# A change to a kernel

A Trainium2 kernel in raw Bass. Each change is traced through the code before it is run; then its result is given, and at the end why.

## The inputs

From the reference program:

~~~python
D_MODEL = 1024
BATCH = 1
SEQ = 1024
DEPTH = 2
DEC_BATCH = 8
DEC_SEQ = 8
PAST_LEN = 8192
PAGE_SIZE = 128
N_EVEN = (DEPTH + 1) // 2
N_ODD = DEPTH // 2
HG_HEADS = 4
HG_KDIM = 128
HG_VDIM = D_MODEL // 2 // HG_HEADS
HG_QDIM = HG_HEADS * HG_KDIM
HG_WIDTH = HG_HEADS * HG_VDIM
MLA_HEADS = 4
QK_NOPE = 128
QK_ROPE = 64
V_HEAD = 128
Q_LORA = 384
KV_LORA = 256
LAT_DIM = KV_LORA + QK_ROPE
MLA_WIDTH = MLA_HEADS * V_HEAD
MLA_SCALE = (QK_NOPE + QK_ROPE) ** -0.5
ROPE_THETA = 10000.0
Q_BLOCK = 128
NEG_BIG = -1e30
TINY = 1e-30
GLA_HEADS = 4
GLA_KEY = D_MODEL // 2
GLA_VAL = D_MODEL
GLA_HK = GLA_KEY // GLA_HEADS
GLA_HV = GLA_VAL // GLA_HEADS
GATE_RANK = 16
GATE_TAU = 16.0
D_FF = 4 * D_MODEL
CHUNK = 64
EPS = 1e-6
EVEN_SPLIT = [HG_QDIM, HG_QDIM, HG_WIDTH, HG_WIDTH, Q_LORA, KV_LORA, QK_ROPE]
EVEN_COLS = sum(EVEN_SPLIT)
ODD_SPLIT = [GLA_KEY, GLA_KEY, GLA_VAL, GLA_VAL, GATE_RANK]
ODD_COLS = sum(ODD_SPLIT)
kernel_name = 'hybrid_hgrn2_mla_gla_decode_step'
~~~

The reference program's inputs, by name, type and shape:

~~~text
x_prompt: float32 [1, 1024, 1024]
x_sample: float32 [8, 8, 1024]
cache_mla: float32 [1, 640, 128, 320]
state_hgrn: float32 [1, 8, 4, 128, 128]
state_gla: float32 [1, 8, 4, 128, 256]
page_table: int32 [8, 64]
norm_mix: float32 [2, 1024]
norm_mlp: float32 [2, 1024]
norm_final: float32 [1024]
w_in_even: float32 [1, 1024, 2752]
lower_bounds: float32 [1, 512]
hgrn_norm: float32 [1, 128]
q_norm: float32 [1, 384]
w_uq: float32 [1, 384, 768]
kv_norm: float32 [1, 256]
w_uk: float32 [1, 4, 256, 128]
w_uv: float32 [1, 4, 256, 128]
w_out_even: float32 [1, 1024, 1024]
w_in_odd: float32 [1, 1024, 3088]
w_alpha2: float32 [1, 16, 512]
b_alpha: float32 [1, 512]
gla_norm: float32 [1, 256]
w_out_odd: float32 [1, 1024, 1024]
w_up: float32 [2, 1024, 4096]
w_down: float32 [2, 4096, 1024]
~~~

## The kernel

This version passes the check below. Parts that the changes do not touch are left out, as marked.

~~~python
import math
from contextlib import ExitStack
import numpy as np
import concourse.bass as bass
from concourse import mybir
F32 = mybir.dt.float32
F32R = mybir.dt.float32r
I32 = mybir.dt.int32
ACT = mybir.ActivationFunctionType
ALU = mybir.AluOpType
AX = mybir.AxisListType
P = 128
D = 1024
KD = D // P
SEQ = 1024
NB, TS = 8, 8
NS = NB * TS
T = SEQ + NS
HEADS = 4
# ... lines 20 to 33 left out
LEVELS = [1, 2, 4, 8, 16, 32, 64]
# ... lines 35 to 60 left out
    def sem(self, name):
        self.sems.append(self.nc.alloc_semaphore(f"{self.name}_{name}"))
        return self.sems[-1]
# ... lines 64 to 67 left out
    def block(self):
        return self.stack.enter_context(self.nc.Block())
# ... lines 70 to 101 stand in the diff
    return pe.matmul(out, w_lo, x_hi, start=False, stop=last, skip_group_check=onto)
def keep_running(pe, K, bank, count):
# ... lines 104 to 108 left out
def load_stage(nc, K, following, second):
    with Stage(nc, "load", K.used) as s:
# ... lines 111 to 117 left out
        def _(sp):
            load_following(sp, K, following, K.first_in)
            fetch(sp, 1)
            sp.dma_start(K.acc[:, 0:KD * P].rearrange("p (k n) -> p k n", n=P), second).then_inc(K.second_in, 16)
# ... lines 122 to 134 left out
def store_stage(nc, K):
    with Stage(nc, "store", K.used) as s:
# ... lines 137 to 141 left out
        turned, squared, rooted, inverted, normed = (s.sem(n) for n in ("turned", "squared", "rooted", "inverted", "normed"))
# ... lines 143 to 149 left out
        def _(pe):
            for tile in range(TILES):
                if tile >= 4:
                    pe.wait_ge(normed, tile - 3)
# ... lines 154 to 169 left out
        def _(dve):
            dve.wait_ge(weight_in, 16)
            for tile in range(TILES):
# ... lines 173 to 178 left out
                dve.scalar_tensor_tensor(out=y[0:n, tile % 4, :], in0=tp[tile % 4][0:n], scalar=rstd[0:n, tile:tile + 1],
                                         in1=weight[0:n, :], op0=ALU.mult, op1=ALU.mult).then_inc(normed, 1)
        @block.sync
        def _(sp):
            sp.dma_start(weight[:], K.norm_final.rearrange("(a d) -> a d", a=1).broadcast_to([P, D])).then_inc(weight_in, 16)
            for tile in range(TILES):
                sp.wait_ge(normed, tile + 1)
# ... lines 186 to 246 left out
class FirstWeights:
# ... lines 248 to 250 left out
    def half(self, i):
        return [v[:, i * 512:(i + 1) * 512] for v in self.views]
# ... lines 253 to 281 left out
    for step in range(KD + LAG):
# ... lines 283 to 301 left out
def mlp_stage(nc, K, name, norm, w_up, w_down, following):
    PAIRS, HALF = FF // (2 * P), T // 2
    C = HALF // 2
    N = len(PRODUCTS)
    at = {p: n for n, p in enumerate(PRODUCTS)}
# ... lines 307 to 317 left out
    STEPS = STEPS_UP + len(DOWN)
# ... lines 319 to 325 left out
    with Stage(nc, name, K.used) as s:
# ... lines 327 to 335 left out
        X = [s.ps(f"X{i}", [P, 2, 512]) for i in range(2)]
        Y, Z = s.ps("Y", [P, 2, 512]), s.ps("Z", [P, 2, 512])
# ... lines 338 to 424 left out
        FIRST_FORMS = {1: (0, 0), 2: (1, 0), 3: (1, 1), B12: (0, 1)}
# ... lines 426 to 493 left out
        def _(act):
# ... lines 495 to 518 left out
            def x_high(p):
                n = place[p]
                for kt in range(4):
                    if p in FIRST_FORMS:
                        odd, half = FIRST_FORMS[p]
# ... lines 524 to 686 left out
        def _(dve):
# ... lines 688 to 691 left out
            def x_low(p):
                n = place[p]
                for kt in range(4):
                    dve.wait_ge(xhi_done, 4 * HIGHS.index(p) + kt + 1)
                    if p in FIRST_FORMS:
                        odd, half = FIRST_FORMS[p]
# ... lines 698 to 703 left out
            def plain_out(m, n):
                part = PARTS[n]
                bank, b, half = {"11": (X[0], b11, 0), "21": (Y, b21, 0), "12": (Z, b12, 1), "22": (X[1], b22, 1)}[part]
# ... lines 707 to 723 left out
            def c_relu(m, p):
                b, half, n = {2: (b11, 0, 0), 7: (b22, 1, 1), 3: (b12, 1, 2)}[p]
# ... lines 726 to 756 left out
            def down_add(v, p):
                i = step_down[v, p]
                g = v % GROUPS
                bank, k, half = {1: (X[v % 2], 0, 0), 2: (Y, 0, 0), 6: (X[v % 2], 0, 1), 5: (Z, 1, 1), 7: (X[v % 2], 1, 1),
# ... lines 761 to 944 left out
def even_stage(nc, K, M):
# ... lines 946 to 949 left out
    at = {name: g for g, name in enumerate(GROUPS)}
# ... lines 951 to 956 left out
    with Stage(nc, "even", K.used) as s:
# ... lines 958 to 960 left out
        bank = [[s.ps(f"bank{i}{c}", [P, 512]) for c in range(NC)] for i in range(2)]
# ... lines 962 to 978 left out
        first = FirstWeights(s, K.first, *(v[:, 0].rearrange("p k n -> p (k n)") for v in (w_hi, w_lo)), hi_done, lo_done)
        s.take_over([K.const_in, K.first_in, K.second_in, *K.x_in])
        second = K.acc[:, 0:KD * P].rearrange("p (k n) -> p k n", n=P)
# ... lines 982 to 1168 left out
def latent_stage(nc, K, M):
# ... lines 1170 to 1183 left out
    at = {name: n for n, (name, _) in enumerate(USES)}
# ... lines 1185 to 1189 left out
    with Stage(nc, "latent", K.used) as s:
# ... lines 1191 to 1207 left out
        def wait_filled(eng, name):
            eng.wait_ge(filled, at[name] + 1)
        def wait_read(eng, name):
            eng.wait_ge(read_dve if USES[at[name]][1] == "D" else read_act, read_at[name])
        def pairs(ap):
# ... lines 1213 to 1230 left out
        def _(pe):
# ... lines 1232 to 1241 left out
            def queries(g):
# ... lines 1243 to 1406 left out
    if step in M.TWICE:
# ... lines 1408 to 1423 left out
        S = [s.ps(f"S{i}", [P, SEQ]) for i in range(2)]
# ... lines 1425 to 1431 left out
        M.levels = K.first[:].bitcast(I32).rearrange("p (l t) -> p l t", l=len(LEVELS) + 1)
# ... lines 1433 to 1598 left out
def even_mix_stage(nc, K, M, following):
    Q = HEADS * TS
    GR, BL = 4, 4
    STEPS = NB * PAGES // (GR * BL)
# ... lines 1603 to 1608 left out
        return 5 if step in M.TWICE else 8
# ... lines 1610 to 1615 left out
    C = SEQ // P
    L, LS, UC = len(LEVELS) + 1, 4, 4
    SLOTS = 2 * STEPS // HEADS
    LEAD = 4
# ... lines 1620 to 1639 left out
        for step in range(STEPS):
# ... lines 1641 to 1648 left out
    at = {name: n for n, (name, _) in enumerate(USES)}
# ... lines 1650 to 1655 left out
    def sigmoids_at(step):
        return any(2 * step + LEAD - SLOTS * h == 14 for h in range(HEADS))
    with Stage(nc, "mix", K.used) as s:
        lat = s.sb("lat", [P, RING - M.AHEAD, ROWF])
        keys = s.sb("keys", [P, 3 * 5 * 256])
# ... lines 1661 to 1668 left out
        hq, logf, hk, hb, soft, q_dec = (K.xT[:, i, :] for i in (M.HQ, M.LOGF, M.HK, M.HB, 4, 5))
        x = [K.xT[:, 6, :], K.xT[:, 7, :]]
        gate_sig, ho = x
        dec = s.sb("dec", [P, 2, T])
        sq, rstd = dec[:, 0, :], dec[:, 1, :]
# ... lines 1674 to 1679 stand in the diff
        levels, starts, own = M.levels, K.acc, s.sb("own", [NS, NB])
        M.kd_more, M.kd_more_in = s.sb("kd_more", [P, 4, LAT]), s.sem("kd_more_in")
        last_dec = s.sb("last_dec", [P, C + NB])
# ... lines 1683 to 1688 stand in the diff
        mask_in, table_in = s.sem("mask_in"), s.sem("table_in")
        kd_in = M.kd_in
# ... lines 1691 to 1705 left out
            "q_silu", "q_ready", "logged", "clamped", "b_made", "k_diff", "expb_out", "k_decay"))
        q_dec_made, k_dec_made, diffed, decayed, x_made, paired, a_out = (s.sem(n) for n in (
# ... lines 1708 to 1714 stand in the diff
            return slice(base + h * P, base + (h + 1) * P)
        def half(ap, m, second):
            n = ap.shape[-1]
            return ap.rearrange("p (n m) -> p n m", m=2 * m)[:, :, m:2 * m] if second else \
                ap.rearrange("p (n m) -> p n m", m=2 * m)[:, :, 0:m]
        def width(n):
            return T if n + 1 < LS else SEQ
# ... lines 1722 to 1743 left out
        def _(sp):
# ... lines 1745 to 1750 left out
            def store_o(h):
                sp.wait_ge(final, h + 1)
# ... lines 1753 to 1763 left out
            def output_gate(h):
                if h:
                    sp.wait_ge(final, h)
                sp.dma_start(gate[:], K.z[row(Z_G, h), :]).then_inc(gate_in, 16)
            def next_query(h):
                sp.wait_ge(x_made, 7 * h + 7)
                sp.wait_ge(paired, L * h + 1)
# ... lines 1771 to 1808 left out
            sp.wait_ge(a_out, L * HEADS)
            load_following(sp, K, following, following_in)
            sp.wait_ge(x_made, 7 * HEADS)
            sp.wait_ge(paired, L * HEADS)
# ... lines 1813 to 1827 left out
        def _(pool):
# ... lines 1829 to 1840 left out
            def difference(h, n):
# ... lines 1842 to 1845 left out
                if n == 1 and h:
                    pool.wait_ge(normed, h)
                if n >= 2:
                    pool.wait_ge(x_made, 7 * h + n - 1)
                w, d = width(n), LEVELS[n]
                blocks = hb[:, 0:w].rearrange("p (n m) -> p n m", m=2 * d)
                pool.tensor_tensor(dec[:, n % 2, 0:w].rearrange("p (n m) -> p n m", m=2 * d), blocks,
                                   blocks[:, :, d - 1:d].broadcast_to([P, w // (2 * d), 2 * d]),
                                   ALU.subtract).then_inc(diffed, 1)
            def own_values(h):
                pool.wait_ge(*emptied(("v", h, 2)))
                if h:
# ... lines 1858 to 1863 stand in the diff
            def slot(n):
                for h in range(HEADS):
                    own_slot = n + LEAD - SLOTS * h
# ... lines 1867 to 1869 left out
                        difference(h, own_slot - 4)
# ... lines 1871 to 1876 stand in the diff
                pool.wait_ge(M.o_stored[i], 16 * HEADS // 2)
# ... lines 1878 to 1880 left out
            for n in range(-2 - LEAD, 0):
# ... lines 1882 to 1889 left out
        def _(pe):
# ... lines 1891 to 1906 left out
            def score(step):
# ... lines 1908 to 1915 left out
                def part(odd, c, j, rows):
# ... lines 1917 to 1927 left out
                    return pe.matmul(out, q[rows, f, b, :], keys[rows, col:col + 256], start=first, stop=last)
                for j in range(GR):
                    part(0, 2, j, slice(0, ROPE))
                for j in range(GR):
                    part(1, 2 if j in turned_groups(M, step) else 0, j, slice(ROPE, P))
# ... lines 1933 to 1945 left out
            def value(step):
# ... lines 1947 to 1951 left out
                for h in range(HEADS):
                    if 2 * (step + 1) == SLOTS * h + 16 - LEAD:
# ... lines 1954 to 1959 stand in the diff
                        end = pe.matmul(O[j * Q:(j + 1) * Q, 0:KV_LORA], pT[:, place[r], j * Q:(j + 1) * Q],
# ... lines 1961 to 1970 left out
            def level(h, li):
                if li == 0:
# ... lines 1973 to 1975 left out
                        pe.wait_ge(h_o_out, h)
# ... lines 1977 to 1991 stand in the diff
                b = bank(("U", h, n))
# ... lines 1993 to 1996 left out
                                    start=True, stop=True)
# ... lines 1998 to 2003 stand in the diff
                    end = pe.matmul(HB[:, c, :], v_tok[:, c, :], a[:, c, :], start=True, stop=(c == 0))
                    if c:
                        end = pe.matmul(HB[:, c, :], state[:, c - 1, :], q_dec[:, c * P:(c + 1) * P], start=False, stop=True)
                end.then_inc(h_valued, 1)
                pe.wait_ge(s0_in, 16 * h + 16)
                pe.wait_ge(gathered, (SLOTS * h + 14 - LEAD) // 2)
                pe.matmul(o_sample, v_tok[0:NS, C, :], a[0:NS, C, 0:NS], start=True, stop=False)
                for bi in range(NB):
                    t = slice(bi * TS, (bi + 1) * TS)
                    end = pe.matmul(o_sample[:, t], s0[:, bi, :], q_dec[:, SEQ + bi * TS:SEQ + (bi + 1) * TS], start=False,
                                    stop=(bi == NB - 1))
                end.then_inc(h_valued, 1)
# ... lines 2016 to 2058 left out
            for step in range(STEPS):
                later = step + 1 < STEPS
# ... lines 2061 to 2076 left out
        def _(act):
            def copy_keys(step, u):
# ... lines 2079 to 2082 left out
                act.activation(keys[:, u * 512:u * 512 + w], bank_of(("k", step, u))[:, 0:w], ACT.Copy).then_inc(read_act, 1)
# ... lines 2084 to 2100 left out
            def sigmoids(h):
                if h:
                    act.wait_ge(f_in, 16 * h)
                if h:
                    act.wait_ge(x_made, 7 * h)
                    act.wait_ge(k_dec_made, h)
                    act.wait_ge(paired, L * (h - 1) + 1)
# ... lines 2108 to 2114 left out
            def gate_sigmoid(h):
                act.wait_ge(gate_in, 16 * h + 16)
                act.wait_ge(paired, L * h + L)
# ... lines 2118 to 2121 left out
            def decay_forms(h):
                if h:
                    act.wait_ge(b_made, h)
                    act.wait_ge(h_valued, 2 * h)
# ... lines 2126 to 2129 left out
            def decays(h, n):
# ... lines 2131 to 2133 left out
                act.activation(half(d, LEVELS[n], True), half(d, LEVELS[n], True), ACT.Exp).then_inc(decayed, 1)
# ... lines 2135 to 2143 left out
            def copy_values(h):
                if h:
                    act.wait_ge(h_valued, 2 * h)
# ... lines 2147 to 2165 left out
            def root(h):
                act.wait_ge(*emptied(("m", h, NC - 1)))
                act.activation(rstd, rstd, ACT.Exp, scale=-0.5).then_inc(rstd_out, 1)
# ... lines 2169 to 2217 left out
            for step in range(STEPS):
                later = step + 1 < STEPS
# ... lines 2220 to 2225 left out
                early = 4 if sigmoids_at(step) else 2
# ... lines 2227 to 2236 left out
        def _(dve):
            def copy_keys(step, u):
# ... lines 2239 to 2242 left out
                dve.tensor_copy(keys[:, u * 512:u * 512 + w], bank_of(("k", step, u))[:, 0:w]).then_inc(read_dve, 1)
# ... lines 2244 to 2281 left out
            def to_chunk_end(h):
# ... lines 2283 to 2285 left out
                for t0, t1, w in ((0, SEQ, P), (SEQ, T, TS)):
                    bl = hb[:, t0:t1].rearrange("p (n m) -> p n m", m=w)
                    end = dve.tensor_tensor(soft[:, t0:t1].rearrange("p (n m) -> p n m", m=w),
                                            bl[:, :, w - 1:w].broadcast_to([P, (t1 - t0) // w, w]), bl, ALU.subtract)
                end.then_inc(k_diff, 1)
            def decayed_queries(h):
# ... lines 2292 to 2295 left out
                dve.tensor_copy(last_dec[:, C:C + NB], q_dec[:, SEQ + TS - 1:T:TS]).then_inc(last_made, 1)
                dve.wait_ge(last_made, h + 1)
# ... lines 2298 to 2303 left out
            def scale(h, n):
                d, w, z = LEVELS[n], width(n), n % 2
                dve.wait_ge(decayed, 7 * h + n + 1)
                if n == 0 and h:
                    dve.wait_ge(gate_made, h)
                if n == 1 and h:
                    dve.wait_ge(ho_stored, 16 * h)
                if n >= 2:
                    dve.wait_ge(paired, L * h + n)
                dve.tensor_tensor(half(x[z][:, 0:w], d, False), half(dec[:, z, 0:w], d, False),
                                  half(hk[:, 0:w], d, False), ALU.mult)
                dve.tensor_tensor(half(x[z][:, 0:w], d, True), half(dec[:, z, 0:w], d, True),
                                  half(hq[:, 0:w], d, True), ALU.mult).then_inc(x_made, 1)
            def keep(h, li):
                dve.wait_ge(paired, L * h + li + 1)
# ... lines 2319 to 2335 stand in the diff
                if li == 0:
                    dve.copy_predicated(a[0:NS, C, 0:NS], levels[0:NS, 0, 0:NS], pair[0]).then_inc(a_out, 1)
                    return
                d = LEVELS[li - 1]
                dve.copy_predicated(half(a[0:NS, C, 0:NS], d, True), half(levels[0:NS, li, 0:NS], d, True),
                                    half(pair[li % 2], d, True)).then_inc(a_out, 1)
            def states(h, n):
                dve.wait_ge(*filled(("U", h, n)))
                b = bank_of(("U", h, n))
                if n == 0 and h:
                    dve.wait_ge(state_stored, 16 * h)
                    dve.wait_ge(h_valued, 2 * h)
# ... lines 2348 to 2356 left out
            def sample_states(h):
                dve.wait_ge(h_valued, 2 * h + 2)
# ... lines 2359 to 2367 left out
            def normalise(h):
                dve.wait_ge(rstd_out, h + 1)
                dve.wait_ge(h_o_out, h + 1)
                dve.scalar_tensor_tensor(out=ho, in0=ho, scalar=w_norm[:, 0:1], in1=rstd, op0=ALU.mult, op1=ALU.mult
                                         ).then_inc(normed, 1)
            def apply_gate(h):
                dve.wait_ge(gate_made, h + 1)
                dve.wait_ge(normed, h + 1)
                dve.tensor_tensor(ho, ho, gate[:], ALU.mult).then_inc(final, 1)
# ... lines 2377 to 2449 left out
            for step in range(STEPS):
                later = step + 1 < STEPS
# ... lines 2452 to 2466 left out
def odd_stage(nc, K, G, following):
# ... lines 2468 to 2473 left out
    at = {name: g for g, name in enumerate(GROUPS)}
# ... lines 2475 to 2480 left out
    LS = 4
# ... lines 2482 to 2500 left out
    with Stage(nc, "odd", K.used) as s:
# ... lines 2502 to 2504 left out
        bank = [[s.ps(f"bank{i}{c}", [P, 512]) for c in range(NC)] for i in range(2)]
# ... lines 2506 to 2524 left out
        diffed, decayed, form_made, last_made, scan_in = (s.sem(n) for n in (
# ... lines 2526 to 2528 left out
        first = FirstWeights(s, K.first, *(v[:, 0].rearrange("p k n -> p (k n)") for v in (w_hi, w_lo)), hi_done, lo_done)
        block = s.block()
        wv = K.w_in_odd[0].rearrange("(k p) n -> p k n", p=P)
        def half(ap, m, second):
            return ap.rearrange("p (n m) -> p n m", m=2 * m)[:, :, m:2 * m] if second else \
                ap.rearrange("p (n m) -> p n m", m=2 * m)[:, :, 0:m]
# ... lines 2535 to 2652 left out
        def _(dve):
# ... lines 2654 to 2694 left out
            def scale(h, n):
# ... lines 2696 to 2711 left out
                dve.tensor_tensor(half(d, m, True), half(d, m, True), half(q[:, 0:w], m, True), ALU.mult).then_inc(form_made, 1)
# ... lines 2713 to 2720 left out
        def _(pool):
            s.clear_used()
            def split(g):
                i = g % 2
                if g == GATE:
                    pool.wait_ge(raw_in[i], 16 * (g // 2 + i))
                    pool.tensor_tensor(w_gate[:, :, 0:GATE_RANK], raw[i][:, :, 0:GATE_RANK],
                                       K.norms[:, 2, :].unsqueeze(2).broadcast_to([P, KD, GATE_RANK]), ALU.mult).then_inc(lo_done, 1)
# ... lines 2729 to 2802 left out
def gla_stage(nc, K, G):
    VC = 2
    V = VC * P
    C = SEQ // P
    L, LS = len(LEVELS) + 1, 4
# ... lines 2808 to 2810 left out
    UC = 512 // V
    SLOTS = L
# ... lines 2813 to 2824 left out
    def banks_in_order():
        uses = []
        for p in range(HEADS + 1):
            for i in range(SLOTS):
# ... lines 2829 to 2832 left out
                if p and i == sample_slot(p):
                    uses.append((("os", p - 1, 0), "A"))
# ... lines 2835 to 2845 left out
    at = {name: n for n, (name, _) in enumerate(USES)}
# ... lines 2847 to 2851 left out
    with Stage(nc, "gla", K.used) as s:
        f = G.f
        v, early_gate = s.sb("v", [P, VC, T]), s.sb("gate", [P, VC, T])
        k_dec, q_dec = s.sb("k_dec", [P, T]), s.sb("q_dec", [P, T + QW - TS])
        o_turned = s.sb("o_turned", [P, 2, V])
# ... lines 2857 to 2867 stand in the diff
        norm_in, cleared, own4_made = s.sem("norm_in"), s.sem("cleared"), s.sem("own4_made")
        k_in, v_in, q_in, gate_in, s0_in = (s.sem(n) for n in ("k_in", "v_in", "q_in", "gate_in", "s0_in"))
# ... lines 2870 to 2876 stand in the diff
        block = s.block()
        def half(ap, m, second):
            return ap.rearrange("p (n m) -> p n m", m=2 * m)[:, :, m:2 * m] if second else \
                ap.rearrange("p (n m) -> p n m", m=2 * m)[:, :, 0:m]
# ... lines 2881 to 2888 left out
        def wait_filled(eng, name):
            eng.wait_ge(filled, at[name] + 1)
# ... lines 2891 to 2898 left out
        def rows(base, h, width=P):
            return slice(base + h * width, base + (h + 1) * width)
        @block.sync
        def _(sp):
            def load_item(h, i):
                n = ITEMS * h + i
                before_h, before = divmod(n - FB, ITEMS)
                sp.wait_ge(paired, L * before_h + max(before - 1, 0) + 1)
# ... lines 2907 to 2919 left out
            def load_queries(h):
                if h:
                    sp.wait_ge(filled, at["os", h - 1, 0] + 1)
                sp.dma_start(q_dec[:, 0:T], K.forms[h, Q_DEC, :, :]).then_inc(q_in, 16)
            def load_gate(h):
                if h + 1 == HEADS:
                    sp.wait_ge(paired, L * HEADS)
                elif h:
                    sp.wait_ge(final, VC * h)
# ... lines 2929 to 2959 left out
        def _(pool):
# ... lines 2961 to 2967 left out
            def own_values(h):
# ... lines 2969 to 2972 left out
                else:
                    for sem, value in zip(G.z_out, G.z_stored):
# ... lines 2975 to 2980 stand in the diff
                sq = sq_of(h)
# ... lines 2982 to 2988 left out
            for p in range(HEADS + 1):
# ... lines 2990 to 2995 stand in the diff
                        store_s0(p - 1)
# ... lines 2997 to 3003 left out
        def _(pe):
# ... lines 3005 to 3008 left out
            def level(h, li):
                if li == 0:
                    wait_item(pe, h, 0)
                    wait_item(pe, h, 1)
                    first, second = item(h, 0), item(h, 1)
# ... lines 3014 to 3023 stand in the diff
                pe.wait_ge(k_in, 16 * h + 16)
# ... lines 3025 to 3050 left out
            def values(h, part):
# ... lines 3052 to 3057 stand in the diff
                    out, of = b[:, n * P:(n + 1) * P], slice(vc * P, (vc + 1) * P)
# ... lines 3059 to 3074 left out
            def sample_values(h):
                b = bank(("os", h, 0))
                pe.wait_ge(a_out, L * h + L)
                wait_read(pe, ("oq", h, 0))
                own_rows = K.ident[:].rearrange("p (j n) -> p j n", n=QW)[:, :, 0:TS]
                for vc in range(VC):
                    out, of = b[:, vc * NS:(vc + 1) * NS], slice(vc * P, (vc + 1) * P)
# ... lines 3082 to 3120 left out
        def _(act):
            def value_out(h, part):
# ... lines 3123 to 3127 left out
                if part == 0 and 2 <= h < HEADS - 1:
                    act.wait_ge(final, VC * (h - 1))
                act.activation(o_of(h)[:, vc, t], b[:], ACT.Copy).then_inc(o_read, 1)
                act.activation(sq_of(h)[:, vc, t], b[:], ACT.Square).then_inc(read_act, 1)
            def sample_out(h):
                b = bank_of(("os", h, 0))[:, 0:VC * NS].rearrange("p (c t) -> p c t", c=VC)
                wait_filled(act, ("os", h, 0))
                if h == HEADS - 1:
                    act.wait_ge(paired, L * HEADS)
                act.activation(o_of(h)[:, :, SEQ:T], b, ACT.Copy)
                act.activation(sq_of(h)[:, :, SEQ:T], b, ACT.Square).then_inc(read_act, 1)
                wait_read(act, ("os", h, 0))
# ... lines 3140 to 3151 left out
            def copy_values(h):
                if h:
                    wait_filled(act, ("os", h - 1, 0))
# ... lines 3155 to 3163 left out
            def gate_silu(h):
                act.wait_ge(*((last_gate_in, 16) if h + 1 == HEADS else (gate_in, 16 * h + 16)))
                act.activation(gate_of(h)[:], gate_of(h)[:], ACT.Silu).then_inc(gate_made, 1)
            def roots(h):
                if h:
                    act.wait_ge(normed, VC * h)
# ... lines 3170 to 3174 left out
                act.activation(rstd[:], rstd[:], ACT.Exp, scale=-0.5).then_inc(rstd_out, 1)
            def queries_out(h):
                wait_filled(act, ("oq", h, 0))
                if h:
                    wait_filled(act, ("os", h - 1, 0))
                act.activation(o_turned[:].rearrange("p m v -> p (m v)"), bank_of(("oq", h, 0))[:], ACT.Copy).then_inc(read_act, 1)
            for p in range(HEADS + 1):
                for i in range(SLOTS):
# ... lines 3183 to 3194 left out
                    if 0 < p < HEADS and i == 7:
                        roots(p - 1)
        @block.vector
        def _(dve):
            def keep(h, li):
                dve.wait_ge(paired, L * h + li + 1)
                a_h = a[:, h % 2, :, :]
                if li == 0:
                    if h >= 2:
# ... lines 3204 to 3215 stand in the diff
                end.then_inc(a_out, 1)
            def states(h, groups):
# ... lines 3218 to 3234 left out
            def sample_states(h):
                wait_filled(dve, ("os", h, 0))
# ... lines 3237 to 3247 left out
            def normalise(h):
                dve.wait_ge(rstd_out, h + 1)
                dve.wait_ge(o_read, 5 * h + 5)
                dve.wait_ge(norm_in, 16)
                for c in range(VC):
                    dve.scalar_tensor_tensor(out=o_of(h)[:, c, :], in0=o_of(h)[:, c, :], scalar=w_norm[:, c:c + 1],
                                             in1=rstd[:], op0=ALU.mult, op1=ALU.mult).then_inc(normed, 1)
            def apply_gate(h):
                dve.wait_ge(gate_made, h + 1)
                for c in range(VC):
                    dve.wait_ge(normed, VC * h + c + 1)
                    dve.tensor_tensor(K.xT[:, VC * h + c, :], o_of(h)[:, c, :], gate_of(h)[:, c, :], ALU.mult).then_inc(final, 1)
# ... lines 3260 to 3277 left out
def even_out_stage(nc, K, M, following):
# ... lines 3279 to 3284 left out
    with Stage(nc, "evenout", K.used) as s:
# ... lines 3286 to 3294 left out
        bank = [[s.ps(f"bank{i}{c}", [P, 512]) for c in range(NC)] for i in range(2)]
# ... lines 3296 to 3304 left out
        first = FirstWeights(s, K.first, *(v[:, 0].rearrange("p k n -> p (k n)") for v in (w_hi, w_lo)), hi_done, lo_done)
# ... lines 3306 to 3432 left out
        def _(pe):
# ... lines 3434 to 3439 left out
            def early(g, k):
# ... lines 3441 to 3508 left out
def odd_out_stage(nc, K, G, following):
    N, VC, LAST = KD, 2, 6
    V = VC * P
    with Stage(nc, "oddout", K.used) as s:
# ... lines 3513 to 3515 left out
        bank = [[s.ps(f"bank{i}{c}", [P, 512]) for c in range(NC)] for i in range(2)]
# ... lines 3517 to 3522 left out
        o_summed, mean_made, logged, rstd_out, normed, final = (s.sem(n) for n in (
            "o_summed", "mean_made", "logged", "rstd_out", "normed", "final"))
        first = FirstWeights(s, K.first, *(v[:, 0].rearrange("p k n -> p (k n)") for v in (w_hi, w_lo)), hi_done, lo_done)
# ... lines 3526 to 3590 left out
        def _(dve):
# ... lines 3592 to 3594 left out
            def normalise(c):
                dve.scalar_tensor_tensor(out=o[:, c, :], in0=o[:, c, :], scalar=G.w_norm[:, c:c + 1],
                                         in1=G.rstd[:], op0=ALU.mult, op1=ALU.mult).then_inc(normed, 1)
            def gate(c):
                dve.wait_ge(normed, c + 1)
                dve.tensor_tensor(K.xT[:, LAST + c, :], o[:, c, :], G.last_gate[:, c, :], ALU.mult).then_inc(final, 1)
# ... lines 3601 to 3608 left out
            dve.wait_ge(rstd_out, 1)
# ... lines 3610 to 3668 left out
        def keep(on, name, shape, dt=F32):
# ... lines 3670 to 3674 left out
        M.HQ, M.LOGF, M.HK, M.HB, M.SIG = 0, 1, 2, 3, 6
# ... lines 3676 to 3694 left out
def second_mixer(nc, K, between, following):
    with ExitStack() as stack:
# ... lines 3697 to 3702 left out
        L = len(LEVELS) + 1
        G.levels = G.starts[:, 0:L * P].bitcast(I32).rearrange("p (l t) -> p l t", l=L)
# ... lines 3705 to 3717 left out
        K.first, K.acc = keep("first", [P, KD * P]), keep("acc", [P, T])
# ... lines 3719 to 3730 left out
def constants():
# ... lines 3732 to 3741 left out
    causal = np.where(t <= s, 0, NEG).astype(f)
    tok, row = np.arange(NS), np.arange(HEADS * TS)
# ... lines 3744 to 3749 stand in the diff
    return dict(c_ident=np.eye(P, dtype=f), c_cos=cos, c_sin=sin, c_rot=rot, c_causal=causal,
                c_newmask=np.where(seen, 0, NEG).astype(f), c_levels=np.stack(pairs, 1).astype(np.int32),
# ... lines 3752 to 3808 left out
~~~

## The check

Each version is built for the chip and then run in the instruction-level simulator with its race detector on. The run must end, and the outputs must be finite and agree with the reference within bounds. A version can fail by a data race, a semaphore race, a deadlock, NaN or inf, wrong values, a read of memory that it has not written, or a refusal by the build. The simulator fills memory that was never written with NaN and refuses most reads of bytes that still belong to an earlier tile.

## Change 1, to the kernel above

~~~diff
--- before.py
+++ after.py
@@ -70,32 +70,36 @@
 def r32(ap):
     return ap.bitcast(F32)
 HALVES = [slice(0, P // 2), slice(P // 2, P)]
-def pair_products(pe, HB, first, second, widest):
+def level_banks(HB):
+    flat = HB.rearrange("p c t -> p (c t)")
+    return [flat[:, i * 512:(i + 1) * 512].rearrange("p (c t) -> p c t", t=P // 2) for i in range(2)]
+def pair_products(pe, bank, first, second, li):
     for c in range(SEQ // P):
-        if widest:
+        if li == len(LEVELS):
             keys, queries = (slice(c * P + b.start, c * P + b.stop) for b in HALVES)
-            end = pe.matmul(HB[HALVES[0], c, HALVES[1]], first[:, keys], second[:, queries], start=True, stop=True)
+            end = pe.matmul(bank[HALVES[0], c, :], first[:, keys], second[:, queries], start=True, stop=True)
         else:
             for b in HALVES:
                 t = slice(c * P + b.start, c * P + b.stop)
-                end = pe.matmul(HB[b, c, b], first[:, t], second[:, t], start=True, stop=True)
+                end = pe.matmul(bank[b, c, :], first[:, t], second[:, t], start=True, stop=True)
     return end
-def keep_pairs(dve, a, levels, HB, li):
+def keep_pairs(dve, a, narrow, levels, bank, li):
     C = SEQ // P
     if li == 0:
-        for b in HALVES:
-            end = dve.copy_predicated(a[b, 0:C, b], levels[b, 0:1, b].broadcast_to([P // 2, C, P // 2]), HB[b, :, b])
-        return end
+        return dve.copy_predicated(narrow, levels[:, 0:1, HALVES[0]].broadcast_to([P, C, P // 2]), bank)
     if li == len(LEVELS):
-        return dve.tensor_copy(a[HALVES[0], 0:C, HALVES[1]], HB[HALVES[0], :, HALVES[1]])
+        return dve.tensor_copy(a[HALVES[0], 0:C, HALVES[1]], bank[HALVES[0]])
     d = LEVELS[li - 1]
     n = P // 2 // (2 * d)
     def later(ap):
         return ap.rearrange("p c (n m) -> p c n m", m=2 * d)[:, :, :, d:2 * d]
-    for b in HALVES:
-        end = dve.copy_predicated(later(a[b, 0:C, b]), later(levels[b, li:li + 1, b]).broadcast_to([P // 2, C, n, d]),
-                                  later(HB[b, :, b]))
-    return end
+    return dve.copy_predicated(later(narrow), later(levels[:, li:li + 1, HALVES[0]]).broadcast_to([P, C, n, d]),
+                               later(bank))
+def spread_pairs(pool, narrow, a, spread, h):
+    early, late = HALVES
+    pool.tensor_copy(a[late, 0:SEQ // P, late], narrow[late]).then_inc(spread, 1)
+    pool.wait_ge(spread, 2 * h + 1)
+    pool.memset(narrow[late], 0.0).then_inc(spread, 1)
 def mm3(pe, out, w_hi, w_lo, x_hi, x_lo, first, last, onto=False):
     pe.matmul(out, w_hi, x_hi, start=first, stop=False, skip_group_check=onto)
     pe.matmul(out, w_hi, x_lo, start=False, stop=False, skip_group_check=onto)
@@ -1674,6 +1678,7 @@
         values, gate = s.sb("values", [P, T]), s.sb("gate", [P, T])
         k_tok, v_tok = s.sb("k_tok", [P, C + 1, P]), s.sb("v_tok", [P, C + 1, P])
         a = s.sb("a", [P, C + 1, P])
+        narrow = a[:, 0:C, HALVES[0]]
         state, s0 = s.sb("state", [P, C, P]), s.sb("s0", [P, NB, P])
         v_own = s.sb("v_own", [NS, NB, P])
         pages = nc.alloc_sbuf_tensor_at("mix_pages", [P, NB * P], I32, offset=nc.sbuf_base - 4 * NB * P)[NS:NS + 1, 0:NB * PAGES]
@@ -1683,6 +1688,7 @@
         w_norm, lb = s.sb("w_norm", [P, 1]), M.lb
         KB = [s.ps(f"KB{i}", [P, 512]) for i in range(KT)]
         S, O, HB = s.ps("S", [P, 2, 512]), s.ps("O", [P, 512]), s.ps("HB", [P, C, P])
+        level_bank = level_banks(HB)
         S_both = S[:, :, 0:256]
         pair = [O[0:NS, 256:256 + NS], O[0:NS, 256 + NS:256 + 2 * NS]]
         o_sample = O[:, 256 + 2 * NS:256 + 3 * NS]
@@ -1708,7 +1714,7 @@
             "q_dec_made", "k_dec_made", "diffed", "decayed", "x_made", "paired", "a_out"))
         s_made, h_valued, h_o_out, rstd_out, own_made, us_out = (s.sem(n) for n in (
             "s_made", "h_valued", "h_o_out", "rstd_out", "own_made", "us_out"))
-        gate_made, normed, final, last_made = (s.sem(n) for n in ("gate_made", "normed", "final", "last_made"))
+        gate_made, normed, final, last_made, spread = (s.sem(n) for n in ("gate_made", "normed", "final", "last_made", "spread"))
         s.take_over(M.o_stored)
         block = s.block()
         def row(base, h):
@@ -1858,6 +1864,11 @@
                     pool.wait_ge(*filled(("S", h - 1, 1)))
                 pool.tensor_tensor(v_own[:], v_tok[0:NS, C:C + 1, :].broadcast_to([NS, NB, P]),
                                    own[:].unsqueeze(2).broadcast_to([NS, NB, P]), ALU.mult).then_inc(own_made, 1)
+            def spread_out(h):
+                pool.wait_ge(a_out, L * h + L - 1)
+                if h:
+                    pool.wait_ge(h_valued, 2 * h)
+                spread_pairs(pool, narrow, a, spread, h)
             def gate_silu(h):
                 pool.wait_ge(gate_sigged, h + 1)
                 pool.tensor_tensor(gate[:], gate[:], gate_sig, ALU.mult).then_inc(gate_made, 1)
@@ -1871,6 +1882,7 @@
                     if own_slot == 11:
                         own_values(h)
                     if own_slot == 14:
+                        spread_out(h)
                         gate_silu(h)
             fetch(1)
             for i in range(2):
@@ -1954,6 +1966,8 @@
                         pe.wait_ge(h_o_out, h + 1)
                     if h and 2 * (step + 1) == SLOTS * h + 4 - LEAD:
                         pe.wait_ge(a_out, L * h + 1)
+                    if 2 * (step + 1) == SLOTS * h + 10 - LEAD:
+                        pe.wait_ge(a_out, L * h + LS)
                 for r in range(BL):
                     for j in range(GR):
                         row = r * (KV_LORA if j in turned_groups(M, step) else LAT)
@@ -1977,15 +1991,16 @@
                     first, second = hk, hq
                 else:
                     pe.wait_ge(x_made, 7 * h + li)
-                    pe.wait_ge(a_out, L * h + li)
+                    if L * h + li > 1:
+                        pe.wait_ge(a_out, L * h + li - 1)
                     first = second = x[(li - 1) % 2]
-                for c in range(C):
-                    t = slice(c * P, (c + 1) * P)
-                    end = pe.matmul(HB[:, c, :], first[:, t], second[:, t], start=True, stop=True)
+                end = pair_products(pe, level_bank[li % 2], first, second, li)
                 if li < LS:
                     before = SLOTS * h - LEAD - 1 + (6 + li if li else first_level_at(h))
                     if before // 2:
                         pe.wait_ge(gathered, before // 2)
+                    if li:
+                        pe.wait_ge(a_out, L * h + li)
                     end = pe.matmul(pair[li % 2], first[:, SEQ:T], second[:, SEQ:T], start=True, stop=True)
                 end.then_inc(paired, 1)
             def chunk_states(h, n):
@@ -1998,6 +2013,7 @@
                 end.then_inc(turned, 1)
             def head_values(h):
                 pe.wait_ge(a_out, L * h + L)
+                pe.wait_ge(spread, 2 * h + 2)
                 pe.wait_ge(s_made, C * h + C)
                 pe.wait_ge(q_dec_made, h + 1)
                 for c in range(C):
@@ -2319,17 +2335,11 @@
                 if li == 0:
                     if h:
                         dve.wait_ge(h_valued, 2 * h)
-                    for g in range(2):
-                        dve.copy_predicated(a[:, 4 * g:4 * g + 4, :], levels[:, 0:1, :].broadcast_to([P, 4, P]),
-                                            HB[:, 4 * g:4 * g + 4, :])
+                        dve.wait_ge(spread, 2 * h)
+                    keep_pairs(dve, a, narrow, levels, level_bank[0], 0)
                     return
-                d = LEVELS[li - 1]
-                n = P // (2 * d)
                 dve.wait_ge(a_out, L * h + li)
-                end = dve.copy_predicated(
-                    a[:, 0:C, :].rearrange("p c (n m) -> p c n m", m=2 * d)[:, :, :, d:2 * d],
-                    half(levels[:, li, :], d, True).unsqueeze(1).broadcast_to([P, C, n, d]),
-                    HB[:].rearrange("p c (n m) -> p c n m", m=2 * d)[:, :, :, d:2 * d])
+                end = keep_pairs(dve, a, narrow, levels, level_bank[li % 2], li)
                 if li >= LS:
                     end.then_inc(a_out, 1)
             def keep_pair(h, li):
@@ -2857,11 +2867,13 @@
         early_o, early_sq, rstd = s.sb("o", [P, 2, VC, T]), s.sb("sq", [P, VC, T]), G.rstd
         k_tok, v_tok = s.sb("k_tok", [P, C + 1, P]), s.sb("v_tok", [P, C + 1, V])
         a = s.sb("a", [P, 2, C + 1, P])
+        narrow = [a[:, i, 0:C, HALVES[0]] for i in range(2)]
         state, s0 = s.sb("state", [P, C, V]), s.sb("s0", [P, 2, NB, V])
         v_own = s.sb("v_own", [NS, 4, V])
         levels, own, last_dec = G.levels, G.own, G.last_dec
         own4, w_norm = s.sb("own4", [NS, 4]), G.w_norm
         HB, PB = s.ps("HB", [P, C, P]), s.ps("PB", [P, 512])
+        level_bank = level_banks(HB)
         ring = [s.ps(f"R{i}", [P, 512]) for i in range(RB)]
         pair = [PB[0:NS, 0:NS], PB[0:NS, NS:2 * NS]]
         f_in = [s.sem(f"f_in{i}") for i in range(FB)]
@@ -2870,7 +2882,7 @@
         filled, read_act, read_dve = s.sem("filled"), s.sem("read_act"), s.sem("read_dve")
         paired, a_out, s_made, o_read, o_summed, own_made, us_made = (s.sem(n) for n in (
             "paired", "a_out", "s_made", "o_read", "o_summed", "own_made", "us_made"))
-        rstd_out, gate_made, normed, final = (s.sem(n) for n in ("rstd_out", "gate_made", "normed", "final"))
+        rstd_out, gate_made, normed, final, spread = (s.sem(n) for n in ("rstd_out", "gate_made", "normed", "final", "spread"))
         state_stored = s.sem("state_stored")
         s0_stored, last_gate_in = [s.sem(f"s0_stored{i}") for i in range(2)], s.sem("last_gate_in")
         s.take_over(G.z_out)
@@ -2975,6 +2987,11 @@
                         pool.wait_ge(sem, value)
                 pool.tensor_tensor(v_own[:], v_tok[0:NS, C:C + 1, :].broadcast_to([NS, 4, V]),
                                    own4[:].unsqueeze(2).broadcast_to([NS, 4, V]), ALU.mult).then_inc(own_made, 1)
+            def spread_out(h):
+                pool.wait_ge(a_out, L * h + L - 1)
+                if h >= 2:
+                    wait_filled(pool, ("os", h - 2, 0))
+                spread_pairs(pool, narrow[h % 2], a[:, h % 2], spread, h)
             def sum_squares(h):
                 pool.wait_ge(o_read, 5 * h + 5)
                 wait_read(pool, ("o", h, 3))
@@ -2990,6 +3007,8 @@
                 for i in range(SLOTS):
                     if 0 < p < HEADS and i == 5:
                         sum_squares(p - 1)
+                    if p < HEADS and i == L - 1:
+                        spread_out(p)
                     if p < HEADS and i == min(slot_of("v", p) + 1, SLOTS - 1):
                         own_values(p)
                     if p and i == update_slot(p) + (2 if p < HEADS else 0):
@@ -3014,10 +3033,12 @@
                 else:
                     wait_item(pe, h, li + 1)
                     first = second = item(h, li + 1)
-                if L * h + li:
-                    pe.wait_ge(a_out, L * h + li)
-                end = pair_products(pe, HB, first, second, li == L - 1)
+                if L * h + li > 1:
+                    pe.wait_ge(a_out, L * h + li - 1)
+                end = pair_products(pe, level_bank[li % 2], first, second, li)
                 if li < LS:
+                    if L * h + li:
+                        pe.wait_ge(a_out, L * h + li)
                     end = pe.matmul(pair[li % 2], first[:, SEQ:T], second[:, SEQ:T], start=True, stop=True)
                 end.then_inc(paired, 1)
             def turn_keys(h):
@@ -3052,6 +3073,7 @@
                 vc, side = part // 2, part % 2
                 b = bank(("o", h, part))
                 pe.wait_ge(a_out, L * h + L)
+                pe.wait_ge(spread, 2 * h + 2)
                 pe.wait_ge(q_in, 16 * h + 16)
                 for n in range(4):
                     c = 4 * side + n
@@ -3204,12 +3226,14 @@
                         wait_filled(dve, ("os", h - 2, 0))
                     else:
                         dve.wait_ge(cleared, h + 1)
-                    keep_pairs(dve, a_h, levels, HB, 0)
+                    if h >= 2:
+                        dve.wait_ge(spread, 2 * h - 2)
+                    keep_pairs(dve, a_h, narrow[h % 2], levels, level_bank[0], 0)
                     dve.copy_predicated(a_h[0:NS, C, 0:NS], levels[0:NS, 0, 0:NS], pair[0]).then_inc(a_out, 1)
                     return
                 d = LEVELS[li - 1]
                 dve.wait_ge(a_out, L * h + li)
-                end = keep_pairs(dve, a_h, levels, HB, li)
+                end = keep_pairs(dve, a_h, narrow[h % 2], levels, level_bank[li % 2], li)
                 if li < LS:
                     end = dve.copy_predicated(half(a_h[0:NS, C, 0:NS], d, True), half(levels[0:NS, li, 0:NS], d, True),
                                               half(pair[li % 2], d, True))
@@ -3744,6 +3768,8 @@
     seen = ((tok[None, None, :] // TS == np.arange(NB)[None, :, None])
             & (tok[None, None, :] % TS <= (row % TS)[:, None, None]))
     pairs = [s == t] + [(s // (2 * m) == t // (2 * m)) & (s % (2 * m) < m) & (t % (2 * m) >= m) for m in LEVELS]
+    for level in pairs[:-1]:
+        level[P // 2:, :P // 2] = level[P // 2:, P // 2:]
     starts = np.ones((P, T), f)
     starts[:, 0:SEQ:P] = 0
     starts[:, SEQ::TS] = 0
~~~

### Trace

1. The hunks in order.
- `level_banks` views HB `[P, 8, 128]` as two `[P, 8, 64]` areas of 512 fp32. `pair_products` and `keep_pairs` use one of them per level. `spread_pairs` is new Pool work on `a`.
- mix: `narrow = a[:, 0:C, 0:64]`, `level_bank`, semaphore `spread`, `spread_out(h)` at own slot 14, and a new wait in `value`.
- mix `level`: the `a_out` wait drops by one level, and a second wait stands before the `pair` matmul. `head_values` waits on `spread`, and `keep` is rewritten.
- gla: two `narrow` views, `level_bank`, `spread`, `spread_out` at slot 7, the same change of waits in `level`, a wait in `values`, and waits in `keep`.
- `constants`: rows 64-127, columns 0-63 of levels 0 to 6 copy columns 64-127.

2. Shapes. HB holds 8·128·4 = 4096 bytes per partition, two banks. `flat[:, i*512:(i+1)*512]` is 2 KiB, one bank. Below level 7, each c writes `bank[b, c, :]`, 64 rows by 64 columns, for b = 0-63 and 64-127, so all 128 partitions are written. At level 7 (`li == len(LEVELS)`, bank 1) only rows 0-63 are written, with keys 0-63 against queries 64-127, and `dve.tensor_copy(a[HALVES[0], 0:C, HALVES[1]], bank[HALVES[0]])` reads only those rows. No unwritten PSUM is read. Every matmul has start and stop set, so cleared accumulate bits in the bank harm nothing.

3. Masks. A late diagonal block now sits in columns 0-63 of partitions 64-127. Is its mask there? `level[P // 2:, :P // 2] = level[P // 2:, P // 2:]` puts it there for levels 0 to 6; the regions are disjoint, and `pairs[:-1]` omits level 7, which no longer uses a mask. The sample pairs read `levels[0:NS, ...]` with NS = 64, rows the edit leaves alone. For d = 32, n = 64//64 = 1; for d = 1, n = 32. The mask `[P, 1, n, d]` broadcasts to `[P, 8, n, d]`, matching `later(narrow)` and `later(bank)`. Each DVE instruction has one PSUM input, and its operands start at partition 0.

4. Final content of `a`. Early/early is written in place and early/late by level 7. Late/late is copied by Pool, and late/early is zeroed by `pool.memset(narrow[late], 0.0)`. Can stale values survive into the next head? Narrow late is zero before each head, first from the initial clear and then from the memset. In gla that clear is guarded by `cleared`; in mix the clearing lines are left out, but the old masked writes also left unmasked entries to be zero for the 128x128 read in `head_values`. The copy moves the whole 64x64 block, so masked entries of late/late become zero as well. The values agree.

5. Pool ordering. `spread_out(h)` waits `a_out >= 8h+7`, so levels 0 to 6 have been kept. Level 7's keep may run beside it, but writes partitions 0-63 while Pool touches 64-127. Copy then memset is a write after read: `pool.wait_ge(spread, 2 * h + 1)` holds the memset until the copy is complete. The Trainium skill says consecutive Pool instructions are no barrier between cores, and this wait is a real order. Both operands are in SBUF, legal for GpSimd.

6. Readers and reuse in mix. `head_values` waits `a_out 8h+8` and `spread 2h+2`. The next `keep(h, 0)` waits `h_valued 2h` and `spread 2h`: for h = 1 the value is 2, copy and memset of head 0. For h = 3 it is 6. Pool additionally waits `h_valued 2h`, so the late block is not overwritten under a PE read. `spread` has one incrementing engine, and each wait's value names one point on it.

7. Reuse in gla, two buffers. `keep(2, 0)` waits `os` of head 0 and `spread 2`; `keep(3, 0)` waits `spread 4`. Pool may be spreading head h-1 meanwhile, in the other buffer. `spread_out(h)` waits `os` of h-2 for h >= 2. `values(h)` waits `spread 2h+2`. Closed.

8. HB ping-pong. Level li writes bank li%2 after `a_out >= 8h+li-1`, which means li-2 is kept. h = 0: levels 0 and 1 need no wait; level 2 waits 1. gla h = 1: level 0 waits 7 (level 6, bank 0), while level 7 may still be read in bank 1; level 1 waits 8. DVE reads the opposite bank from the one PE writes, so the collision the Trainium skill's PSUM page describes is avoided. In mix HB also holds head outputs; `head_values` waits for all eight keeps, and level 0 waits `h_o_out >= h` before returning to level use.

9. The pair bank. In gla both pair areas share PB, so the PE write of level li must not meet the DVE read of li-1: `pe.wait_ge(a_out, L * h + li)` stands before that matmul. At level 0 of head 1 it waits 8. In mix the same wait stands under `if li`; level 0 follows the previous head's completed work.

10. Does the weaker wait expose `value`, which writes O, the mix pair bank? SLOTS = 2·32//4 = 16. The `gathered` counts are 8h+1 for levels 1 and 2 and 8h+2 for level 3, so value step 8h+1 lies between levels 2 and 3. The next one, step 8h+2, has 2·(8h+3) = 16h+6 = SLOTS·h+10-LEAD. Level 4's old wait `8h+4` ordered level 3's pair read before it; now level 4 waits only 8h+3. The new `pe.wait_ge(a_out, L * h + LS)` is exactly 8h+4 in that step. For step 8h+1, level 2 still waits 8h+2 before its pair, as formerly; what orders level 2's own pair read is in left-out lines, and the printed change removes nothing from it.

11. Cycles. The new wait in `value` needs only level 3, which step 10 places before it, and was formerly met by level 4. Pool at own slot 14 needs keep 6, whose last difference was made at own slot 10 and which precedes any need for this head's gate. `gate_silu` already waits through `gate_sigged` on all eight levels of the head, so `spread_out` ahead of it asks for less. In gla, slot 7 follows `sum_squares(p-1)` and needs keep(p, 6); nothing printed makes that keep wait on Pool work after slot 7. The full PE and Pool loops in mix are left out, so a hidden cycle through page fetches is not wholly excluded.

12. Other dependents. `load_following` waits `a_out` for all levels before reusing the masks. x reuse is governed by `paired`, still incremented once per level after its last matmul. `keep_pairs` returns its last instruction for the increment in every branch. SBUF does not grow; one semaphore is added in each of two stages.

13. Weighing. No fault stands in the printed lines. The riskiest new access is the value matmul into O beside DVE's read of level 3's pair, closed by `pe.wait_ge(a_out, L * h + LS)`; next is Pool's memset of `narrow[late]`, closed by the `spread` waits. The remaining doubt is the hidden schedule around Pool, a possible hang. The forecast is that the version passes.

Verdict before the run: it passes the check (chance of passing: 83 in 100).

### Result

The version failed with a data race.

~~~text
RaceCondition: Serialization hazard (Pool instruction with Q7 core 4 reading SBUF partitions 64-79 then Pool instruction with Q7 core 0 reading SBUF partitions 64-79): the earlier instruction completes at semaphore $149 >= 32 and engine Pool has only waited for $149 >= 16 when the current instruction issues; two Q7 cores both reading, or both writing, the same 16 SBUF partitions at the same time can corrupt data and hang the Pool engine (seen on trn2 hardware). Make the Pool engine wait for the earlier instruction's completion before it issues the current one.
Earlier instruction:
I-7021 :  PL DMACopy out=[dt.float32@mix_lat_set+7680:[[10240, 128], [1, 1280]]] in=[dt.float32@in_cache_mla_set:[[1280, 20480], [1, 1280]], dt.int32@mla_index_set+22:[[128, 128], [1, 1]], R[Pool_last_index_7019]] queue=qPoolDynamic mode=Copy oob_is_err=True cce_op=AluOpType.bypass single_packet=False ant_dge_precooked=False  update:S[mix_lat_in10]+=16
Current instruction:
I-7041 :  PL TensorCopy wait:S[mix_a_out]>=7 out=[dt.float32@mix_a_set+73792:[[1152, 64], [128, 8], [1, 64]]] in=[dt.float32@mix_a_set+73728:[[1152, 64], [128, 8], [1, 64]]]  update:S[mix_spread]++1
~~~

## Trying a fix

The earlier instruction is a page gather, `I-7021`; it completes at `$149 >= 32`, while Pool has waited only for 16. Its index operand spans 128 partitions, so core 4 reads 64-79. `I-7041` is head 0's copy in `spread_pairs`. Its operands start at partition 64 (73728 = 64·1152), so core 0 reads 64-79. Its wait `mix_a_out >= 7` orders DVE, not that gather. The fault comes from `narrow[late]` given to Pool. The memset, and the same pair in gla, shift cores against full-height Pool work too. A repair can avoid shifted Pool operands, or make Pool wait for or drain the earlier instructions around them; the fetch semaphores are mostly unprinted. DVE has no such cores, and `keep` at level 7 already waits for level 6, so the spread belongs there in both stages.

~~~diff
--- before.py
+++ after.py
@@ -96,9 +96,9 @@
     return dve.copy_predicated(later(narrow), later(levels[:, li:li + 1, HALVES[0]]).broadcast_to([P, C, n, d]),
                                later(bank))
-def spread_pairs(pool, narrow, a, spread, h):
+def spread_pairs(dve, narrow, a, spread, h):
     early, late = HALVES
-    pool.tensor_copy(a[late, 0:SEQ // P, late], narrow[late]).then_inc(spread, 1)
-    pool.wait_ge(spread, 2 * h + 1)
-    pool.memset(narrow[late], 0.0).then_inc(spread, 1)
+    dve.tensor_copy(a[late, 0:SEQ // P, late], narrow[late]).then_inc(spread, 1)
+    dve.wait_ge(spread, 2 * h + 1)
+    dve.memset(narrow[late], 0.0).then_inc(spread, 1)
 def mm3(pe, out, w_hi, w_lo, x_hi, x_lo, first, last, onto=False):
     pe.matmul(out, w_hi, x_hi, start=first, stop=False, skip_group_check=onto)
@@ -1865,9 +1865,4 @@
                 pool.tensor_tensor(v_own[:], v_tok[0:NS, C:C + 1, :].broadcast_to([NS, NB, P]),
                                    own[:].unsqueeze(2).broadcast_to([NS, NB, P]), ALU.mult).then_inc(own_made, 1)
-            def spread_out(h):
-                pool.wait_ge(a_out, L * h + L - 1)
-                if h:
-                    pool.wait_ge(h_valued, 2 * h)
-                spread_pairs(pool, narrow, a, spread, h)
             def gate_silu(h):
                 pool.wait_ge(gate_sigged, h + 1)
@@ -1883,5 +1878,4 @@
                         own_values(h)
                     if own_slot == 14:
-                        spread_out(h)
                         gate_silu(h)
             fetch(1)
@@ -2340,4 +2334,6 @@
                     return
                 dve.wait_ge(a_out, L * h + li)
+                if li == L - 1:
+                    spread_pairs(dve, narrow, a, spread, h)
                 end = keep_pairs(dve, a, narrow, levels, level_bank[li % 2], li)
                 if li >= LS:
@@ -2988,9 +2984,4 @@
                 pool.tensor_tensor(v_own[:], v_tok[0:NS, C:C + 1, :].broadcast_to([NS, 4, V]),
                                    own4[:].unsqueeze(2).broadcast_to([NS, 4, V]), ALU.mult).then_inc(own_made, 1)
-            def spread_out(h):
-                pool.wait_ge(a_out, L * h + L - 1)
-                if h >= 2:
-                    wait_filled(pool, ("os", h - 2, 0))
-                spread_pairs(pool, narrow[h % 2], a[:, h % 2], spread, h)
             def sum_squares(h):
                 pool.wait_ge(o_read, 5 * h + 5)
@@ -3008,6 +2999,4 @@
                     if 0 < p < HEADS and i == 5:
                         sum_squares(p - 1)
-                    if p < HEADS and i == L - 1:
-                        spread_out(p)
                     if p < HEADS and i == min(slot_of("v", p) + 1, SLOTS - 1):
                         own_values(p)
@@ -3234,4 +3223,6 @@
                 d = LEVELS[li - 1]
                 dve.wait_ge(a_out, L * h + li)
+                if li == L - 1:
+                    spread_pairs(dve, narrow[h % 2], a_h, spread, h)
                 end = keep_pairs(dve, a_h, narrow[h % 2], levels, level_bank[li % 2], li)
                 if li < LS:
~~~

Pool no longer touches `a` from partition 64, so its cores stay aligned there. On DVE, `a_out >= 8h+7` orders level 6 before the copy, and `spread` orders copy before memset; both increments per head remain, so the waits in `head_values`, `values` and `keep` stand. Level 0 already waited for earlier readers. No cycle is added, since the copy needs only DVE's own past. The remaining risk is a second fault in the ping-pong of banks or the left-out schedule around O. Chance of passing: 83 in 100.

The patched version passed the check.

The check finds no race once copy and memset run on DVE; the patched version was not run on a chip. The patch cures the fault, but gives up the overlap of Pool's spread with level 7's keep. "the same pair in gla" against "full-height Pool work" is a guess: the printed `v_tok[0:NS, C:C + 1, :]` covers partitions 0-63, and `sum_squares` is partly left out. No run tested the gla hunks alone.

## Why change 1 failed

The rule, from the message, is that Pool's cores count from the operand's start partition, and that two cores reading, or writing, the same 16 partitions at once is a fault even when the bytes differ. Before the change, the printed Pool operands start at partition 0 (`hb[:, 0:w]`, `gate[:]`), so each core keeps its own partitions. On a chip such a pair can corrupt data and hang the Pool engine, as the message says was seen on trn2 hardware.

The trace in hindsight. Step 5 went wrong. It ended "Both operands are in SBUF, legal for GpSimd" after ordering only copy against memset, and applied the core warning to that pair alone. It never asked which core serves partition 64, nor set the new instructions against their Pool neighbours.

The printed code shows a clash without the left-out gather. After `spread_out(h)` comes `gate_silu(h)`, which writes `gate[:]` from partition 0, so core 4 writes 64-79. The memset before it writes 64-79 with core 0. Before `gate_silu(h)` Pool waits for `spread` only to `2 * h + 1`, not to `2 * h + 2`, and in the printed lines `gate_sigged` does not depend on it (this pair was not reached: the check stopped earlier). The patched version takes both instructions off Pool, so this pair goes too.

Step 11 also gives a reason that does not show, by the waits it names, that `spread_out` "asks for less" than `gate_silu`. `gate_sigmoid` waits `paired` 8h+8, and level 7's product waits only `a_out` 8h+6, while `spread_out` needs 8h+7. The same step puts keep 6's difference at own slot 10, but `difference(h, own_slot - 4)` makes it, n = 5, at own slot 9; slot 10 serves level 7. Those slips led to no fault.

Step 13 is false where it says that no fault stands in the printed lines and that the memset is closed by the `spread` waits: those waits hold back DVE and PE, but not Pool's next instruction. It placed the remaining doubt on a hang.

To carry over. When a change adds a Pool instruction whose operand does not start at partition 0, map its cores from that start and compare them with every neighbouring Pool instruction, gathers included, that Pool has not waited for, even when the buffers differ.
